# A change to a kernel

A Trainium2 kernel in raw Bass. Each change is traced through the code before it is run; then its result is given, and at the end why.

## The inputs

From the reference program:

~~~python
D_MODEL = 1024
BATCH = 1
SEQ = 1024
DEPTH = 1
DEC_BATCH = 8
DEC_SEQ = 16
PAST_LEN = 256
CHUNK = 64
MIX_W = D_MODEL // 2
HEAD_DIM = 64
LRU_BLOCKS = MIX_W // HEAD_DIM
LRU_BD = MIX_W // LRU_BLOCKS
LRU_CONV = 4
LRU_C = 8.0
SWA_HEADS = MIX_W // HEAD_DIM
SWA_KV = max(1, SWA_HEADS // 4)
WINDOW = 128
WINDOW_CHUNKS = WINDOW // CHUNK
RWKV_HEADS = MIX_W // HEAD_DIM
RWKV_HD = HEAD_DIM
W_LORA = 64
A_LORA = 64
G_LORA = 128
RWKV_COLS = 3 * MIX_W + W_LORA + A_LORA + G_LORA
RWKV_SPLITS = [MIX_W, 2 * MIX_W, 3 * MIX_W, 3 * MIX_W + W_LORA, 3 * MIX_W + W_LORA + A_LORA]
N_BRANCH = 3
SWA_COLS = (SWA_HEADS + 2 * SWA_KV) * HEAD_DIM
IN_COLS = 2 * MIX_W + SWA_COLS + RWKV_COLS + N_BRANCH * D_MODEL
IN_SPLITS = [MIX_W, 2 * MIX_W, 2 * MIX_W + SWA_COLS, 2 * MIX_W + SWA_COLS + RWKV_COLS]
N_MEM = 256
X_HEADS = 4
X_HD = D_MODEL // X_HEADS
D_FF = 11 * D_MODEL // 4
FFN_CONV = 3
RMS_EPS = 1e-6
GN_EPS = 64e-5
NEG = -1e30
~~~

The reference program's inputs, by name, type and shape:

~~~text
x_prompt: float32 [1, 1024, 1024]
x_sample: float32 [8, 16, 1024]
mem_prompt: float32 [1, 256, 1024]
state_lru_conv: float32 [1, 8, 3, 512]
state_lru_h: float32 [1, 8, 512]
cache_swa_k: float32 [1, 8, 128, 2, 64]
cache_swa_v: float32 [1, 8, 128, 2, 64]
state_rwkv_shift: float32 [1, 8, 1, 1792]
state_rwkv: float32 [1, 8, 8, 64, 64]
cache_mem_k: float32 [1, 8, 256, 4, 256]
cache_mem_v: float32 [1, 8, 256, 4, 256]
state_ffn_conv: float32 [1, 8, 2, 5632]
norm_mix: float32 [1, 1024]
w_in: float32 [1, 1024, 6656]
b_gate: float32 [1, 3, 1024]
lru_conv_w: float32 [1, 4, 512]
lru_conv_b: float32 [1, 512]
lru_gate_w: float32 [1, 2, 8, 64, 64]
lru_gate_b: float32 [1, 2, 512]
lru_lambda: float32 [1, 512]
swa_sink: float32 [1, 8]
rwkv_mu: float32 [1, 1792]
rwkv_w0: float32 [1, 512]
rwkv_w2: float32 [1, 64, 512]
rwkv_a0: float32 [1, 512]
rwkv_a2: float32 [1, 64, 512]
rwkv_g2: float32 [1, 128, 512]
rwkv_k_k: float32 [1, 512]
rwkv_k_a: float32 [1, 512]
rwkv_r_k: float32 [1, 8, 64]
rwkv_ln_w: float32 [1, 512]
rwkv_ln_b: float32 [1, 512]
w_branch: float32 [1, 3, 512, 1024]
w_out: float32 [1, 1024, 1024]
norm_x: float32 [1, 1024]
norm_mem: float32 [1, 1024]
w_xq: float32 [1, 1024, 1024]
w_mem_kv: float32 [1, 1024, 2048]
w_xo: float32 [1, 1024, 1024]
norm_ffn: float32 [1, 1024]
w_up: float32 [1, 1024, 5632]
ffn_conv_w: float32 [1, 3, 5632]
w_down: float32 [1, 2816, 1024]
norm_final: float32 [1024]
~~~

## The kernel

This version passes the check below. Parts that the changes do not touch are left out, as marked.

~~~python
from contextlib import ExitStack
import numpy as np
import concourse.bass as bass
from concourse import mybir
F32 = mybir.dt.float32
F32R = mybir.dt.float32r
ALU = mybir.AluOpType
ACT = mybir.ActivationFunctionType
AX = mybir.AxisListType
P = 128
D = 1024
KD = D // P
SEQ = 1024
NB, NS = 8, 16
T = SEQ + NB * NS
TC = 384
NTC = T // TC
TT = T // P
MIX = 512
KM = MIX // P
NH, HD = 8, 64
CH = 64
NCH = SEQ // CH
FF = 2816
KF = FF // P
# ... lines 26 to 29 left out
DEC = float(np.exp(-0.5))
# ... lines 31 to 36 stand in the diff
       ("norm_mem", 8), ("norm_ffn", 8), ("ffn_conv_w", 132), ("norm_final", 8)]
# ... lines 38 to 44 left out
def shape_masks():
# ... lines 46 to 60 left out
    col = np.arange(KM * P)[None, :] + np.zeros((P, 1), int)
# ... lines 62 to 69 left out
MROWS = MRESET + TC + P
# ... lines 71 to 82 stand in the diff
    def sb(self, name, shape, dt=F32):
        return self.ctx.enter_context(self.nc.sbuf_tensor(f"{self.name}_{name}", shape, dt))
    def banks(self, n=8):
        return [self.ctx.enter_context(self.nc.psum_tensor(f"{self.name}_bank{i}", [P, 512], F32)) for i in range(n)]
    def sem(self, name):
        if name not in self.sems:
            self.sems[name] = self.nc.alloc_semaphore(f"{self.name}_{name}")
        return self.sems[name]
class Units:
    def __init__(self, st, tag, tiles):
        self.tiles = tiles
        self.raw = [st.sb(f"{tag}_raw{s}", [P, KD, P]) for s in range(2)]
        self.lo, self.hi = ([st.sb(f"{tag}_{n}{s}", [P, KD, P], F32R) for s in range(2)] for n in ("lo", "hi"))
        self.arrived = [st.sem(f"{tag}_w_arrived{s}") for s in range(2)]
        self.rounded, self.rest = st.sem(f"{tag}_w_rounded"), st.sem(f"{tag}_w_rest")
        self.ready, self.used = st.sem(f"{tag}_unit_ready"), st.sem(f"{tag}_unit_used")
        units = sorted((slots[0], slots[1], j, col, n) for j, (_, _, parts) in enumerate(tiles) for col, n, slots in parts)
        self.units = [(j, col, n) for _, _, j, col, n in units]
        self.half_at = {s: (u, i) for u, unit in enumerate(units) for i, s in enumerate(unit[0:2])}
        self.first = [parts[0][2][0] for _, _, parts in tiles]
        self.last = [parts[-1][2][1] for _, _, parts in tiles]
        self.closed_by = [max(u for u, unit in enumerate(self.units) if unit[0] == j) + 1 for j in range(len(tiles))]
        self.hi_at = {min(self.last[j - 2] + 2, self.first[j] - 2): j for j in range(2, len(tiles))}
        self.lo_at = {s + 1: j for s, j in self.hi_at.items()}
        self.load_at = {s: j + 2 for s, j in self.lo_at.items() if j + 2 < len(tiles)}
# ... lines 108 to 110 left out
    def load(self, eng, j):
        if j >= 2:
            eng.wait_ge(self.rest, j - 1)
        eng.dma_start(self.raw[j % 2][:], self.tiles[j][0]).then_inc(self.arrived[j % 2], 16)
    def split_hi(self, act, j):
        act.wait_ge(self.arrived[j % 2], 16 * (j // 2 + 1))
        if j >= 2:
            act.wait_ge(self.ready, self.closed_by[j - 2])
        act.copy(self.hi[j % 2][:], self.raw[j % 2][:]).then_inc(self.rounded, 1)
    def split_lo(self, dve, j):
        dve.wait_ge(self.rounded, j + 1)
        dve.tensor_tensor(self.lo[j % 2][:], self.raw[j % 2][:], self.hi[j % 2][:].bitcast(F32), ALU.subtract).then_inc(self.rest, 1)
    def bank(self, u, banks):
        return banks[u % len(banks)][:, 0:self.units[u][2]]
    def half(self, pe, slot, operands, banks, x_ready=None):
        if slot not in self.half_at:
            return
        u, second = self.half_at[slot]
        j, col, n = self.units[u]
        xh, xl = operands[self.tiles[j][1]]
# ... lines 131 to 152 left out
    def __init__(self, st, env, io, banks, turned, weighted):
        self.st, self.io, self.banks, self.ident = st, io, banks, env["mask"]("ident")
        self.turned, self.weighted = turned, weighted
        ring = lambda count, name, shape: [st.sb(f"{name}{i}", shape) for i in range(count)]
        self.q, self.k, self.v = ring(self.RING, "q", [P, 4, CH]), ring(self.RING, "k", [P, 2, P]), ring(self.RING, "v", [P, P])
        self.x, self.stat, self.vt = ring(3, "scores", [P, 4, P]), ring(3, "stat", [P, 6, 4]), ring(3, "v_t", [P, P])
        self.pt, self.ob = st.sb("probs_t", [P, 4, P]), ring(2, "attended", [P, 4, CH])
        self.sink, self.sinkq, self.nsink = st.sb("sink", [P, NH]), st.sb("sink_of_row", [P, 4]), st.sb("sink_negated", [P, 4])
# ... lines 161 to 164 left out
        _, nk = self.keys(c)
# ... lines 166 to 170 left out
    def load(self, sp, c):
        S, zt, s = self.st.sem, self.io["z"], c % self.RING
        lo, nk = self.keys(c)
        if c >= self.RING:
            sp.wait_ge(S("scores"), c - self.RING + 1)
        keys = slice(lo, lo + nk)
        arrived = S(f"chunk_in{s}")
        sp.dma_start(self.q[s][:], zt[Z_Q:Z_K, :, c * CH:(c + 1) * CH].rearrange("n p t -> p n t")).then_inc(arrived, 16)
        sp.dma_start(self.k[s][:, 0, 0:nk], zt[Z_K, :, keys]).then_inc(arrived, 16)
        for b in range(2):
            sp.dma_start(self.k[s][64 * b:64 * b + 64, 1, 0:nk], zt[Z_K, 64 - 64 * b:128 - 64 * b, keys]).then_inc(arrived, 16)
        sp.dma_start(self.v[s][:, 0:nk], zt[Z_V, :, keys]).then_inc(arrived, 16)
    def score(self, pe, c):
        S, s = self.st.sem, c % self.RING
# ... lines 185 to 188 left out
        _, nk = self.keys(c)
# ... lines 190 to 194 left out
        S = self.st.sem
        _, nk = self.keys(c)
# ... lines 197 to 203 left out
        S = self.st.sem
        _, nk = self.keys(c)
# ... lines 206 to 214 left out
        S, x, z = self.st.sem, self.x[c % 3], self.stat[c % 3]
        _, nk = self.keys(c)
# ... lines 217 to 225 left out
        S = self.st.sem
# ... lines 227 to 231 left out
        S = self.st.sem
        _, nk = self.keys(c)
# ... lines 234 to 238 left out
        S = self.st.sem
# ... lines 240 to 242 left out
        S = self.st.sem
# ... lines 244 to 251 left out
        S, z = self.st.sem, self.stat[c % 3]
# ... lines 253 to 265 left out
        S, x, z = self.st.sem, self.x[c % 3], self.stat[c % 3]
        _, nk = self.keys(c)
# ... lines 268 to 276 left out
        S = self.st.sem
# ... lines 278 to 284 left out
        banks, GB = [bank(f"dense{i}") for i in range(4)], [bank(f"gate{i}") for i in range(2)]
        SUMS = GB[0]
        S, sb = st.sem, st.sb
        dense, xh, xl, rs = env["dense"], env["xh"], env["xl"], env["rs"]
        vec, masks = env["vec"], env["masks"]
        V = lambda n, k: vec[:, VAT[n] + k:VAT[n] + k + 1]
        cols = lambda c: slice(c * TC, (c + 1) * TC)
# ... lines 292 to 316 left out
        at = lambda times, slot: [f for f in sorted(times) if times[f] == slot]
# ... lines 318 to 678 left out
        S = st.sem
        sb = st.sb
        two = lambda name, shape: [sb(f"{name}{i}", shape) for i in range(2)]
        vec, ident, head = env["vec"], env["mask"]("ident"), env["mask"]("head")
        V = lambda n, k: vec[:, VAT[n] + k:VAT[n] + k + 1]
        wide = lambda n, k: V(n, k).broadcast_to([P, TC])
        dense, rs = env["dense"], env["rs"]
        START, END = env["slots"]["prepare"]
        z_tiles = {j: Z_Q + i for i, j in enumerate(j for j in range(len(dense.tiles)) if START <= dense.first[j] < END and dense.tiles[j][1] == "x")}
        units = {s + 1: u for s, (u, second) in dense.half_at.items() if second and START <= s < END}
        ring_of = {u: i for i, u in enumerate(sorted(units.values()))}
# ... lines 690 to 711 left out
        at = lambda times, h: [x for x in sorted(times) if times[x] == h]
# ... lines 713 to 783 left out
                    pool.tensor_copy(env["decay_end"][:, f, c * TC // CH:(c * TC + n) // CH], d[:, CH - 1:n:CH]).then_inc(S("decay_end"), 1)
                    if n < TC:
                        pool.tensor_copy(env["decay_end"][:, f, NCH:], d[:, n + NS - 1::NS]).then_inc(S("decay_end_sample"), 1)
# ... lines 787 to 1024 left out
    def __init__(self, st, env, io, banks):
        self.st, self.io, self.banks, self.ident = st, io, banks, env["mask"]("ident")
        sb, NK = st.sb, self.NK
        self.q, self.k, self.v = sb("q_all", [P, 4, NB * NS]), sb("k_new", [P, 2, T - SEQ + P]), sb("v_new", [P, T - SEQ + P])
        self.qs = sb("q_by_sample", [P, NB, 4, NS])
        self.sink, self.ob = sb("sink_of_line", [P, 1]), sb("attended_sample", [P, 4, NB * NS])
        self.kc, self.vc = sb("k_sample", [P, 2, NB, NK]), sb("v_sample", [NK, NB, P])
        self.x, self.stat, self.pt = sb("scores_sample", [P, NB, NK + 1]), sb("stat_sample", [P, 3, NB]), sb("probs_t_sample", [NK, NB, P])
# ... lines 1033 to 1035 left out
    def sem(self, name):
        return self.st.sem("sample_" + name)
    def load(self, eng):
        S, io, zt = self.sem, self.io, self.io["z"]
        eng.dma_start(self.q[:], zt[Z_Q:Z_K, :, SEQ:T].rearrange("n p t -> p n t")).then_inc(S("qkv_in"), 16)
        eng.dma_start(self.k[:, 0], zt[Z_K, :, SEQ - P:T]).then_inc(S("qkv_in"), 16)
        for b in range(2):
            eng.dma_start(self.k[64 * b:64 * b + 64, 1], zt[Z_K, 64 - 64 * b:128 - 64 * b, SEQ - P:T]).then_inc(S("qkv_in"), 16)
        eng.dma_start(self.v[:], zt[Z_V, :, SEQ - P:T]).then_inc(S("qkv_in"), 16)
        eng.dma_start(self.sink[:], io["sink_lines"]).then_inc(S("qkv_in"), 16)
        eng.dma_start(self.kc[:, :, :, NS:self.NK], io["swa_k"]).then_inc(S("cache_in"), 16)
        eng.dma_start(self.vc[NS:self.NK], io["swa_v"]).then_inc(S("cache_in"), 16)
    def store_caches(self, eng):
        S, io = self.sem, self.io
# ... lines 1050 to 1054 left out
        S = self.sem
# ... lines 1056 to 1058 left out
        S, q, k = self.sem, self.q, self.k
# ... lines 1060 to 1065 left out
        S = self.sem
# ... lines 1067 to 1071 left out
        S = self.sem
# ... lines 1073 to 1076 left out
        S, NK = self.sem, self.NK
# ... lines 1078 to 1093 left out
        S, NK, x, z = self.sem, self.NK, self.x, self.stat
# ... lines 1095 to 1105 left out
        S = self.sem
# ... lines 1107 to 1109 left out
        S, NK, x, z = self.sem, self.NK, self.x, self.stat
# ... lines 1111 to 1117 left out
        S, NK = self.sem, self.NK
# ... lines 1119 to 1123 left out
        S, NK = self.sem, self.NK
# ... lines 1125 to 1127 left out
        S = self.sem
# ... lines 1129 to 1135 left out
        S = self.sem
# ... lines 1137 to 1140 left out
def stage_windows(nc, env, io):
    with Stage(nc, "windows") as st:
# ... lines 1143 to 1145 left out
        S, sb = st.sem, st.sb
        dense, ms = env["dense"], env["mem_rs"]
# ... lines 1148 to 1152 left out
        units = {s + 1: u for s, (u, second) in dense.half_at.items() if second and START <= s < END}
# ... lines 1154 to 1158 left out
        at = lambda times, h: [x for x in sorted(times) if times[x] == h]
        with nc.Block() as block:
# ... lines 1161 to 1189 left out
                sp.wait_ge(sample.sem("stored"), 16 * 4)
# ... lines 1191 to 1236 left out
            def _(pe):
                operands = {"mem": (env["mem_hi"], env["mem_lo"])}
                for h in SLOTS:
# ... lines 1240 to 1252 left out
                        sample.turn(pe, h - TURN)
# ... lines 1254 to 1260 stand in the diff
        OUT, NRM = bank("attended"), bank("norm")
# ... lines 1262 to 1265 left out
        dense, rs = env["dense"], env["rs"]
        START, END = env["slots"]["delta"]
# ... lines 1268 to 1274 stand in the diff
        KBt = two("K_B_tok", [P, 2, W4])
# ... lines 1276 to 1287 left out
        OT = two("o", t4)
        X, U = st.sb("X", [P, W4]), st.sb("U", [P, W4])
        dev2 = dev = st.sb("dev", t4)
        Sx, Stmp = st.sb("state", half), st.sb("state_sum", half)
        S0c = keys[:].rearrange("p q w n t -> p (q w n t)").rearrange("p (n b v) -> p n b v", n=KM, b=NB)
        LAST = TT - 1
        X0T, O0 = (AR[(LAST + 1) % 3][:, :, w, :] for w in range(2))
        S = st.sem
        mask, vec = env["mask"], env["vec"]
# ... lines 1297 to 1316 left out
        with nc.Block() as block:
            @block.sync
            def _(eng):
# ... lines 1320 to 1333 left out
                def load_bonus(n):
                    if n:
                        eng.wait_ge(S("branch_out"), n)
                    for w in range(2):
# ... lines 1338 to 1344 stand in the diff
                    if h - 2 in emptied_at:
                        store_gates(emptied_at[h - 2])
                def store_gates(u):
# ... lines 1348 to 1359 stand in the diff
                        load_bonus(n)
                    for q in range(9):
                        fill(r, q, dense_at)
                    if 1 <= r + 1 < TT:
                        load_tokens(r + 1)
                    if r + 2 < TT:
                        load_tile(r + 2)
# ... lines 1367 to 1386 stand in the diff
            @block.scalar
            def _(act):
# ... lines 1389 to 1393 left out
                def sigmoid(u):
                    act.wait_ge(dense.used, u + 1)
# ... lines 1396 to 1404 left out
                def copy_l(t):
# ... lines 1406 to 1408 left out
                    for s in range(2):
                        act.copy(LL[:, s].rearrange("p w n t -> p (w n t)"), INV[:, s, :]).then_inc(S("L"), 1)
                def deviation2(n):
                    act.wait_ge(S("centred"), n + 1)
                    act.activation(dev2[:], OT[n % 2][:], ACT.Square).then_inc(S("dev2"), 1)
                def deviation(n):
                    act.wait_ge(S("var"), n + 1)
                    act.activation(flat(dev[:]), NRM[:], ACT.Sqrt, scale=1.0 / HD, bias=env["eps"][:, 1:2]).then_inc(S("dev"), 1)
# ... lines 1417 to 1423 stand in the diff
                    for ct in range(KM):
                        o = OT[n % 2][:, ct]
                        act.activation(o, o, ACT.Identity, scale=vb1("rwkv_ln_w", ct), bias=vb1("rwkv_ln_b", ct)).then_inc(S("affine"), 1)
                for r in ROUNDS:
# ... lines 1428 to 1474 left out
                    for q in (12, 13, 14):
# ... lines 1476 to 1481 stand in the diff
# ... lines 1482 to 1486 left out
                def dense_at(h):
                    if h in emptied_at:
                        empty(emptied_at[h])
                    if h in dense.lo_at:
                        dense.split_lo(dve, dense.lo_at[h])
                def empty(u):
                    _, col, n = dense.units[u]
# ... lines 1494 to 1500 stand in the diff
                    tt(by_head(X[rows(c), :]), XU[rows(c), :, 0:KM * HD].rearrange("p s (n v) -> p s n v", n=KM),
                       by_head(Z1[b % 2][rows(c), :]), ALU.add).then_inc(S("X_added"), 1)
                def new_state(b, c):
                    n = 2 * b + c
                    dve.wait_ge(S("S_update"), n + 1)
# ... lines 1506 to 1508 left out
                    tt(Sx[:], Stmp[:], env["decay_end"][:, :, n:n + 1].broadcast_to(half), ALU.mult).then_inc(S("state"), 1)
# ... lines 1510 to 1537 left out
                def mask_rows(part, src):
                    if part:
                        dve.wait_ge(S("S_update"), NCH + 1)
                    else:
                        dve.wait_ge(S("U_copied"), NCH + 1)
                    for s in range(NB):
                        dve.tensor_scalar(Um[:, s, :], src[:], env["sample_rows"][:, s:s + 1], None, ALU.mult).then_inc(S("row_masked"), 1)
                def sample_attended(b):
                    dve.wait_ge(S("O_part"), NCH + 1)
                    dve.wait_ge(S("X0T_copied"), 4)
                    dve.wait_ge(S(f"out_stored{b % 2}"), 16 * (b // 2))
                    for c, src in enumerate((OUT[:], XU[:, 0, :])):
                        part = src.rearrange("p (n t) -> p n t", n=KM)[:, :, chunk(c)]
                        tt(OT[b % 2][:, :, chunk(c)], part, O0[:, :, chunk(c)], ALU.add).then_inc(S("o_sample"), 1)
                def sample_state():
                    dve.wait_ge(S("S_update"), NCH + 2)
                    for ct, src in enumerate((INV[:, 0], INV[:, 1], NRM[:], XU[:, 1])):
                        bk = src.rearrange("p (b v) -> p b v", b=NB)
                        link(tt(S0c[:, ct], S0c[:, ct], bk, ALU.add))
                        tt(S0c[:, ct], S0c[:, ct], env["decay_end"][:, ct, NCH:].rearrange("p (b o) -> p b o", o=1).broadcast_to([P, NB, HD]),
                           ALU.mult).then_inc(S("state_sample"), 1)
                for r in ROUNDS:
# ... lines 1560 to 1637 left out
                        merge(t, 4)
# ... lines 1639 to 1644 stand in the diff
                operands = {"x": (env["xh"], env["xl"])}
# ... lines 1646 to 1648 left out
                col = lambda p, n=HD: slice(p * n, (p + 1) * n)
# ... lines 1650 to 1854 left out
    def __init__(self, st, tag, tiles, uses, raw, split):
        self.tiles, self.raw, self.hi, self.lo = tiles, raw[0], split[0], split[1]
        self.raw_of, self.split_of = raw[1], split[2]
        self.upto = [sum(uses[:j + 1]) for j in range(len(uses))]
        self.before_raw, self.before_split, self.turn = [], [], []
        for j in range(len(tiles)):
            same = [i for i in range(j) if self.raw_of(i) == self.raw_of(j)]
            self.before_raw.append(same[-1] if same else None)
            self.turn.append(len(same) + 1)
            same = [i for i in range(j) if self.split_of(i) == self.split_of(j)]
            self.before_split.append(same[-1] if same else None)
        self.arrived = [st.sem(f"{tag}_w_arrived{s}") for s in range(len(self.raw))]
        self.rounded, self.rest, self.done = st.sem(f"{tag}_w_rounded"), st.sem(f"{tag}_w_rest"), st.sem(f"{tag}_unit_done")
    def load(self, eng, j):
        if j >= len(self.tiles):
            return
        (src, kt), r = self.tiles[j], self.raw_of(j)
        if self.before_raw[j] is not None:
            eng.wait_ge(self.rest, self.before_raw[j] + 1)
        eng.dma_start(self.raw[r][:, 0:kt], src).then_inc(self.arrived[r], 16)
    def split_hi(self, act, j):
        if j >= len(self.tiles):
            return
        kt, r, s = self.tiles[j][1], self.raw_of(j), self.split_of(j)
        act.wait_ge(self.arrived[r], 16 * self.turn[j])
        if self.before_split[j] is not None:
            act.wait_ge(self.done, self.upto[self.before_split[j]])
        act.copy(self.hi[s][:, 0:kt], self.raw[r][:, 0:kt]).then_inc(self.rounded, 1)
    def split_lo(self, dve, j):
        if j >= len(self.tiles):
            return
        kt, r, s = self.tiles[j][1], self.raw_of(j), self.split_of(j)
        dve.wait_ge(self.rounded, j + 1)
        dve.tensor_tensor(self.lo[s][:, 0:kt], self.raw[r][:, 0:kt], self.hi[s][:, 0:kt].bitcast(F32), ALU.subtract).then_inc(self.rest, 1)
    def multiply(self, pe, j, bank, operand, k0, start, stop, before=None):
# ... lines 1890 to 1904 left out
R1_AT, R2_AT, PIECES_AT, W_AT, RS_AT, KEPT_AT, SMALL_AT, LATE_KIB = 0, 72, 144, 169.5, 193.5, 198, 202, 206.5
R2_CHUNK = 24
W_MORE_AT = R2_AT + 2 * R2_CHUNK + 12
class Late(Stage):
    def __init__(self, nc, name, base):
        super().__init__(nc, name)
        self.base = base
    def at(self, kib, name, shape, dt=F32):
        return self.nc.alloc_sbuf_tensor_at(f"{self.name}_{name}", shape, dt, offset=self.base + int(kib * 1024))
def late_weights(late):
    part = lambda n, kib, dt: late.at(kib, f"w_{n}", [P, KD, P], dt)
    raw = [part("raw0", W_AT, F32), part("raw1", W_AT + 4, F32), part("raw2", W_MORE_AT, F32)]
    hi = [part("hi0", W_AT + 8, F32R), part("hi1", W_AT + 16, F32R), part("hi2", W_MORE_AT + 4, F32R)]
    lo = [part("lo0", W_AT + 12, F32R), part("lo1", W_AT + 20, F32R), part("lo2", W_MORE_AT + 8, F32R)]
# ... lines 1919 to 1925 stand in the diff
    order = [(kind, f) for f in range(KD) for kind in (0, 1)] + [(2, f) for f in range(KD)] + [("out", f) for f in range(KD)]
    Q_ORDER = (2, 0, 1)
    units = [(kind, f, c) for kind, f in order for c in range(NTC)] + [("q", f, c) for c in Q_ORDER for f in range(KD)]
    tile_of = [n // NTC for n in range(len(order) * NTC)] + [len(order) + i for i in range(NTC * KD)]
    at = {key: n for n, key in enumerate(units)}
# ... lines 1931 to 1933 left out
    LAST = qu(KD)
    weight = lambda kind, f: (io["w_out"][f], KD) if kind == "out" else (io["w_branch"][kind * KD + f], KM)
    tiles = [weight(kind, f) for kind, f in order] + [(io["w_xq"][f], KD) for c in Q_ORDER for f in range(KD)]
    ring = lambda j: j % 2 if j < qt(KD) else (0, 1, 2)[(j - qt(KD)) % 3]
    raws, hi, lo = env["late_weights"]
    W = Weights(st, "w", tiles, [NTC] * len(order) + [1] * (NTC * KD), (raws, ring), (hi, lo, ring))
# ... lines 1940 to 1943 left out
    INS, OUTS_, RAWS = 5, 3, 6
    pieces = st.at(PIECES_AT, "pieces", [P, INS + OUTS_ + 3 + RAWS, TC])
    ins, outs = (lambda i: pieces[:, i % INS]), (lambda o: pieces[:, INS + o % OUTS_])
    tmp, raw = (lambda i: pieces[:, INS + OUTS_ + i % 3]), (lambda r: pieces[:, INS + OUTS_ + 3 + r % RAWS])
    roots = st.at(RS_AT, "rs", [P, NTC, TC])
    sq, sumsq, rs = tmp, (lambda c: raw(c)), (lambda c: roots[:, c])
    masks = env["late_masks"]
    ident, ones = masks[:, 0:P], masks[:, P:2 * P]
# ... lines 1952 to 1979 left out
    dense = lambda n: banks[bank_no[n]][:, 0:TC]
# ... lines 1981 to 1994 left out
    operand_of = {0: lambda k, c: (R1[:, k, cols(c)], R1[:, KM + k, cols(c)]), 1: lambda k, c: (R1[:, 2 * KM + k, cols(c)], R1[:, 3 * KM + k, cols(c)]),
                  2: lambda k, c: (R2[:, c, k], R2[:, c, KM + k]), "out": lambda k, c: (R1[:, k, cols(c)], R1[:, KD + k, cols(c)]),
                  "q": lambda k, c: (R2[:, c, k], R2[:, c, KD + k])}
    branch_no = lambda br, c, k: br * NTC * KM + c * KM + k
    branch = [(br, c, k) for br in range(3) for c in range(NTC) for k in range(KM)]
    SPLIT_AT = {-1: branch[0:4], 0: branch[4:8], 1: branch[8:12], 2: branch[12:16], 3: branch[16:20], 4: branch[20:24]}
# ... lines 2001 to 2005 left out
    def emptied(eng, n):
        kind, f, c = units[n]
        if kind == "q":
# ... lines 2009 to 2020 stand in the diff
                sp.wait_ge(S("taken"), i - INS + 1)
            if what == "partial":
                n = out_no(1, f, c)
                sp.wait_ge(S(f"stored{n % OUTS_}"), 16 * (n // OUTS_ + 1))
            src = {"gate": lambda: io["gates"][f, :, cols(c)], "partial": lambda: io["partial"][:, f, cols(c)],
# ... lines 2026 to 2035 left out
        def load_group(g):
# ... lines 2037 to 2043 left out
            for j in range(NB // 2):
# ... lines 2045 to 2047 left out
# ... lines 2048 to 2059 stand in the diff
            if n >= 2 and units[n - 2][0] in (1, "out"):
# ... lines 2061 to 2065 left out
            if opens(n):
                if n == LAST:
                    sp.wait_ge(W.done, through(KD - 1))
# ... lines 2069 to 2075 stand in the diff
                sp.dma_start(kv[:, KD:], io["kv"][:, KD:]).then_inc(S("values_in"), 16)
        for i in range(KD + 3, 2 * KD + 5):
            W.load(sp, qt(i))
# ... lines 2079 to 2102 left out
    def gpsimd(pool):
        pool.wait_ge(S("branch_rest"), len(branch))
        for n in range(at["out", 0, 0], Q0):
# ... lines 2106 to 2110 left out
            else:
                pool.wait_ge(S("added"), i - 2)
                pool.tensor_tensor(sumsq(c), sumsq(c), sq(i), ALU.add).then_inc(S("added"), 1)
# ... lines 2114 to 2118 left out
# ... lines 2119 to 2128 stand in the diff
                act.wait_ge(W.done, at[2, 0, 0])
            act.copy(R1[:, f, cols(c)], tmp(c)).then_inc(S("merged_rounded"), 1)
        def output_row(f, c):
# ... lines 2132 to 2136 left out
            act.activation(R2[:, c, f], outs(n), ACT.Copy, scale=V("norm_x", f)).then_inc(S("x_rounded"), 1)
            if i >= 3:
                act.wait_ge(S("added"), i - 2)
# ... lines 2140 to 2146 stand in the diff
            act.copy(v[:, m, f:f + 512], banks[5 + n % 2][:]).then_inc(S("v_copied"), 1)
        def exponentials(u):
            act.wait_ge(S("centred"), u + 1)
            act.activation(s_[u % 3][:], s_[u % 3][:], ACT.Exp, scale=SC).then_inc(S("exp"), 1)
        def copy_probs(u):
            act.wait_ge(S("probs_turned"), u + 1)
            for n in range(2):
                act.copy(pt[:, 2 * n:2 * n + 2].rearrange("p h m t -> p (h m t)"), banks[2 + n][:]).then_inc(S("probs_t"), 1)
# ... lines 2155 to 2184 left out
        def copy_samples():
            i = len(out_no_of)
            r = i % 2
            act.wait_ge(S(f"out_stored{r}"), 16 * (i // 2))
            for n in range(2):
                act.wait_ge(S("samples_turned"), n + 1)
                act.copy(o[r][:, 4 * n:4 * n + 4], dt_(n)).then_inc(S("out_copied"), 1)
            act.wait_ge(S("out_copied"), 2 * i + 2)
            act.dma_start(io["xo"][:, :, SEQ:T], o[r][:]).then_inc(S(f"out_stored{r}"), 16)
# ... lines 2194 to 2207 stand in the diff
            elif kind == "out":
                output_row(f, c)
            if n - 1 in SUMS_AT:
                root(SUMS_AT[n - 1])
# ... lines 2212 to 2264 left out
    def vector(dve, ffn_step):
        tt, stt = dve.tensor_tensor, dve.scalar_tensor_tensor
        steps = [0]
        def link(ins):
            steps[0] += 1
# ... lines 2270 to 2280 stand in the diff
            if n >= OUTS_:
                dve.wait_ge(S(f"stored{n % OUTS_}"), 16 * (n // OUTS_))
        def inverse(c):
            i = SUMMED.index(c)
            dve.wait_ge(S("root"), i + 1)
            dve.reciprocal(rs(c), rs(c)).then_inc(S("inverse"), 1)
# ... lines 2287 to 2362 left out
        def first_rest(u):
            t = UNIT_TILE[u]
            if t == 0:
                dve.wait_ge(S("added"), KD * NTC)
                dve.wait_ge(S("summed"), NTC)
            for n in range(2):
# ... lines 2369 to 2377 stand in the diff
                    operand_lo(n - 2)
                    inverse(2)
                    empty(n - 1)
                else:
                    empty(n - 1)
# ... lines 2383 to 2389 stand in the diff
                inverse(SUMS_AT[n - 2])
        W.split_lo(dve, qt(10))
        empty_q(8)
        W.split_lo(dve, qt(11))
# ... lines 2394 to 2444 left out
    def tensor(pe, ffn_step):
        def sums(c):
            i = SUMMED.index(c)
            pe.wait_ge(S("masks_in"), 16)
# ... lines 2449 to 2455 stand in the diff
                emptied(pe, before_in_bank[n])
            before = None
            if f == 0:
                name, count = {0: ("branch_rest", lambda k: branch_no(0, c, k)), 1: ("branch_rest", lambda k: branch_no(1, c, k)),
                               2: ("branch_rest", lambda k: branch_no(2, c, k)), "out": ("merged_rest", lambda k: row(k, c)),
                               "q": ("x_rest", lambda k: row(k, c))}[kind]
                before = lambda k: pe.wait_ge(S(name), count(k) + 1)
# ... lines 2463 to 2616 left out
        weigh(8)
# ... lines 2618 to 2624 stand in the diff
    def unit(key, ws):
        units.append(key)
        tiles_of.append(range(len(tiles), len(tiles) + len(ws)))
        tiles.extend(ws)
    for c in range(NTC):
        for f in range(KD):
            unit(("xo", c, f, 0), [(io["w_xo"][f], KD)])
        for p in range(KF):
            for s in range(2):
                unit(("up", c, p, s), [(io["w_up"][p + s * KF], KD)])
        for f in range(KD):
            unit(("down", c, f, 0), [(io["w_down"][f][:, k0:k0 + n, :], n) for k0, n in PARTS])
    return units, tiles_of, tiles
def ffn_programs(st, mix, banks, env, io):
    SUMS = banks[7]
    S, vec = st.sem, env["vec"]
    V = lambda n, k: vec[:, VAT[n] + k:VAT[n] + k + 1]
    units, tiles_of = env["ffn_units"]
    N = len(units)
    at = {key: n for n, key in enumerate(units)}
    done_at = lambda n: tiles_of[n][-1] + 1
    W, E = env["ffn_weights"], env["ffn_operands"]
    h_at = lambda part, k: 1.5 * k if part == "hi" else 33 + 1.5 * k if k < 12 else 84 + 1.5 * (k - 12)
    H = [[st.at(h_at(part, k), f"h_{part}{k}", [P, TC], F32R) for k in range(KF)] for part in ("hi", "lo")]
    XT = st.at(52, "xt", [P, KD, TC])
    RAW = 4
    raw = st.at(102, "raw", [P, RAW, TC])
    spare = raw[:].rearrange("p n t -> p (n t)")
    state = spare[:, 0:2 * KF * NB * 2].rearrange("p (f b k) -> p f b k", f=2 * KF, k=2)
# ... lines 2654 to 2663 left out
    sq, sumsq, rs = rows("square", SMALL_AT + 1.5, SMALL_AT + 3), rows("sum", PIECES_AT + 24, 130), rows("rs", 99, 100.5)
    ones = env["late_masks"][:, P:2 * P]
    padded = lambda x: x[:, 2 + BODY:PAD].rearrange("p (b s) -> p b s", b=NB)
    by_sample = lambda x: x.rearrange("p (b s) -> p b s", b=NB)
    cols = lambda c: slice(c * TC, (c + 1) * TC)
# ... lines 2669 to 2671 left out
    dense = lambda n: banks[bank_no[n]][:, 0:TC]
# ... lines 2673 to 2965 left out
    def tensor(pe):
# ... lines 2967 to 3003 left out
# ... lines 3004 to 3013 stand in the diff
            def _(sp):
                load_row, step, finish = ffn["sync"](sp)
                mix["sync"](sp, load_row, step)
# ... lines 3017 to 3051 left out
def input_tiles(st, in_tiles, start, io):
# ... lines 3053 to 3064 left out
    for i in range(2 * KD):
        if i < early:
            part = (begin + 36 + 2 * i, begin + 37 + 2 * i)
        elif i < early + held:
            part = (after + 2 * (i - early), after + 2 * (i - early) + 1)
        else:
            part = (after + CARRY + 4 * (i - early - held), after + CARRY + 4 * (i - early - held) + 2)
# ... lines 3072 to 3074 left out
    for i, f in enumerate(range(Z_G, Z_N)):
        tiles.append((io["w_in"][f], "x", three(begin + 6 * i)))
    slots["delta"] = (begin, begin + 6 * (Z_N - Z_G))
    return Units(st, "win", tiles), slots
def hybrid_stream_step(nc, io):
# ... lines 3080 to 3104 stand in the diff
               "sample_rows": masks[:, MROWS:MHEADS],
               "heads_of": lambda f: masks[:, MHEADS + f * NH:MHEADS + (f + 1) * NH],
               "heads_to": lambda f: masks[0:NH, MHEADS + KM * NH + f * P:MHEADS + KM * NH + (f + 1) * P]}
        pairs = [(kind, f) for g in range(KM) for kind, f in (("rw", 2 * g), ("rw", 2 * g + 1), ("lx", g), ("ly", g))]
        env["in_tiles"] = pairs + [("rw", f) for f in range(2 * KM, NRW)]
        start = {"rw": Z_RW, "lx": Z_LX, "ly": Z_LY}
# ... lines 3111 to 3117 stand in the diff
                env["mem_hi"], env["mem_lo"] = (hold(f"mem_{n}", [P, KD, NMEM], F32R) for n in ("hi", "lo"))
                env["mem_rs"] = hold("mem_rs", [P, NMEM], F32)
                env["carried"] = [early.enter_context(nc.psum_tensor(f"carried{i}", [P, 512], F32)) for i in range(2)]
# ... lines 3121 to 3124 left out
def lay_out(i):
    c = np.ascontiguousarray
    feat = lambda x: c(x.T.reshape(-1, P, x.shape[0]).transpose(1, 0, 2))
    tiles = lambda w: c(w.reshape(w.shape[0] // P, P, w.shape[1] // P, P).transpose(2, 1, 0, 3))
# ... lines 3129 to 3189 left out
~~~

## The check

Each version is built for the chip and then run in the instruction-level simulator with its race detector on. The run must end, and the outputs must be finite and agree with the reference within bounds. A version can fail by a data race, a semaphore race, a deadlock, NaN or inf, wrong values, a read of memory that it has not written, or a refusal by the build. The simulator fills memory that was never written with NaN and refuses most reads of bytes that still belong to an earlier tile.

## Change 1, to the kernel above

~~~diff
--- before.py
+++ after.py
@@ -31,6 +31,7 @@
 Z_LX, Z_LY, Z_Q, Z_K, Z_V, Z_RW, Z_G, Z_N = 0, 4, 8, 12, 13, 14, 28, 52
 NRW = Z_G - Z_RW
 CARRY = 4
+GATES = 3
 VEC = [("norm_mix", 8), ("b_gate", 24), ("lru_conv_w", 16), ("lru_conv_b", 4), ("lru_gate_b", 8),
        ("lru_lambda", 4), ("rwkv_mu", 14), ("rwkv_w0", 4), ("rwkv_a0", 4), ("rwkv_k_k", 4),
        ("rwkv_k_a", 4), ("rwkv_r_k", 4), ("rwkv_ln_w", 4), ("rwkv_ln_b", 4), ("norm_x", 8),
@@ -71,12 +72,15 @@
 MHEADS = MROWS + NB
 MW = MHEADS + KM * (NH + P)
 class Stage:
-    def __init__(self, nc, name):
-        self.nc, self.name, self.ctx, self.sems = nc, name, ExitStack(), {}
+    def __init__(self, nc, name, within=None):
+        self.nc, self.name, self.ctx, self.sems, self.within = nc, name, ExitStack(), {}, within
     def __enter__(self):
         self.ctx.__enter__()
         return self
     def __exit__(self, *e):
+        if self.within:
+            self.within.sems |= {f"{self.name}_{n}": sem for n, sem in self.sems.items()}
+            return self.ctx.__exit__(*e)
         self.nc.clear_and_free_semaphores(list(self.sems.values()))
         self.nc.all_engine_barrier()
         return self.ctx.__exit__(*e)
@@ -1254,7 +1258,8 @@
                     if h in (WEIGH, WEIGH + 1):
                         sample.weigh(pe, h - WEIGH)
 def stage_delta(nc, env, io):
-    with Stage(nc, "delta") as st:
+    late, first = env["late"], env["late_first"]
+    with Stage(nc, "delta", env["shared"]) as st:
         two_banks = lambda name: st.ctx.enter_context(nc.psum_tensor(f"{st.name}_{name}", [P, 2, 512], F32))
         bank = lambda name: st.ctx.enter_context(nc.psum_tensor(f"{st.name}_{name}", [P, 512], F32))
         INV, XU = two_banks("inverse"), two_banks("solve")
@@ -1268,7 +1273,6 @@
         gate_tile = {j: i for i, j in enumerate(j for j in range(len(dense.tiles)) if START <= dense.first[j])}
         emptied_at = {s + 1: u for s, (u, second) in dense.half_at.items() if second and START <= s < END}
         ring_of = {u: i for i, u in enumerate(sorted(emptied_at.values()))}
-        GATES = 3
         gates = [st.sb(f"gates{i}", [P, TC]) for i in range(GATES)]
         AR = [st.sb(f"AR_{i}", [P, KM, 2, P]) for i in range(3)]
         Vt = [st.sb(f"V_tok_{i}", [P, W4]) for i in range(3)]
@@ -1338,7 +1342,7 @@
                         eng.dma_start(BG[:, w], io["features"][4 + w, :, :, n * P:(n + 1) * P]).then_inc(S("bonus_in"), 16)
                 def store_branch(n):
                     eng.wait_ge(S("branch_out"), n + 1)
-                    eng.dma_start(io["branch"][2, :, :, n * P:(n + 1) * P], OT[n % 2][:]).then_inc(S(f"out_stored{n % 2}"), 16)
+                    eng.dma_start(io["branch"][2, :, :, n * P:(n + 1) * P], OT[n % 2][:]).then_inc(late.sem(f"delta_out_stored{n % 2}"), 16)
                 def dense_at(h):
                     if h in dense.load_at:
                         dense.load(eng, dense.load_at[h])
@@ -1348,12 +1352,15 @@
                     j, col, n = dense.units[u]
                     i = ring_of[u]
                     eng.wait_ge(S("gates"), i + 1)
-                    eng.dma_start(io["gates"][gate_tile[j], :, col:col + n], gates[i % GATES][:]).then_inc(S(f"gates_stored{i % GATES}"), 16)
+                    eng.dma_start(io["gates"][gate_tile[j], :, col:col + n], gates[i % GATES][:]).then_inc(late.sem(f"delta_gates_stored{i % GATES}"), 16)
                 load_tile(0)
                 load_tokens(0)
                 load_tile(1)
                 for r in ROUNDS:
                     n = r - 2
+                    if n == LAST:
+                        eng.wait_ge(S("S_update"), NCH + 2)
+                        first["sync"](eng)
                     if is_tile(n - 1):
                         store_branch(n - 1)
                     if is_tile(n):
@@ -1367,20 +1374,16 @@
                     if r == LAST:
                         eng.wait_ge(S("KG"), TT)
                         eng.dma_start(S0c, io["s0"]).then_inc(S("state0_in"), 16)
+                    if r == LAST + 2:
+                        store_branch(LAST)
+                        eng.wait_ge(S("state"), NCH)
+                        eng.dma_start(io["o_state_p"], Sx[:]).then_inc(late.sem("delta_states_stored"), 16)
+                        eng.wait_ge(S("state_sample"), KM)
+                        eng.dma_start(io["o_state_s"], S0c).then_inc(late.sem("delta_states_stored"), 16)
                     for q in range(9, 15):
                         fill(r, q, dense_at)
                 for h in range(END, END + 3):
                     dense_at(h)
-                store_branch(LAST)
-                eng.wait_ge(S("state"), NCH)
-                eng.dma_start(io["o_state_p"], Sx[:]).then_inc(S("stored"), 16)
-                eng.wait_ge(S("state_sample"), KM)
-                eng.dma_start(io["o_state_s"], S0c).then_inc(S("stored"), 16)
-                eng.wait_ge(S("stored"), 16 * 2)
-                for slot in range(GATES):
-                    eng.wait_ge(S(f"gates_stored{slot}"), 16 * (len(ring_of) // GATES))
-                for slot in range(2):
-                    eng.wait_ge(S(f"out_stored{slot}"), 16 * ((TT + 1 - slot) // 2))
             @block.gpsimd
             def _(pool):
                 pool.memset(Sx[:], 0.0).then_inc(S("state_zero"), 1)
@@ -1417,7 +1420,7 @@
                 def attended(b):
                     act.wait_ge(S("O_part"), 2 * b + 2)
                     if b >= 2:
-                        act.wait_ge(S(f"out_stored{b % 2}"), 16 * (b // 2))
+                        act.wait_ge(late.sem(f"delta_out_stored{b % 2}"), 16 * (b // 2))
                     act.copy(flat(OT[b % 2][:]), OUT[:]).then_inc(S("o"), 1)
                 def affine(n):
                     act.wait_ge(S("normed"), n + 1)
@@ -1476,6 +1479,8 @@
                         fill(r, q, dense_at)
                 for h in range(END, END + 2):
                     dense_at(h)
+                act.wait_ge(dense.used, len(dense.units))
+                first["scalar"](act)
             @block.vector
             def _(dve):
                 steps = [0]
@@ -1494,7 +1499,7 @@
                     i = ring_of[u]
                     dve.wait_ge(dense.ready, u + 1)
                     if i >= GATES:
-                        dve.wait_ge(S(f"gates_stored{i % GATES}"), 16 * (i // GATES))
+                        dve.wait_ge(late.sem(f"delta_gates_stored{i % GATES}"), 16 * (i // GATES))
                     tt(gates[i % GATES][:], dense.bank(u, dense_banks), rs[:, col:col + n], ALU.mult).then_inc(dense.used, 1)
                 def add_x(b, c):
                     dve.wait_ge(S("X"), 2 * b + c + 1)
@@ -1639,6 +1644,7 @@
                     for q in (13, 14):
                         fill(r, q, dense_at)
                 dense_at(END)
+                first["vector"](dve)
             @block.tensor
             def _(pe):
                 mm_ = lambda *a, **k: pe.matmul(*a, skip_group_check=True, **k)
@@ -1919,7 +1925,6 @@
     return raw, hi, lo
 def mix_programs(st, banks, env, io):
     NBK = 7
-    SUMS = banks[NBK]
     S, vec = st.sem, env["vec"]
     V = lambda n, k: vec[:, VAT[n] + k:VAT[n] + k + 1]
     cols = lambda c: slice(c * TC, (c + 1) * TC)
@@ -2009,12 +2014,34 @@
             eng.wait_ge(S("q"), n - Q0 + 1)
         else:
             eng.wait_ge(S("taken"), piece_of[units[n]] + 1)
+    def load_branch(sp, br, c, k):
+        r = branch_no(br, c, k)
+        if r >= RAWS:
+            sp.wait_ge(S("branch_rest"), r - RAWS + 1)
+        sp.dma_start(raw(r), io["branch"][br, :, k, cols(c)]).then_inc(S(f"branch_in{r % RAWS}"), 16)
+    def branch_hi(act, br, c, k):
+        r = branch_no(br, c, k)
+        act.wait_ge(S(f"branch_in{r % RAWS}"), 16 * (r // RAWS + 1))
+        act.copy(operand_of[br](k, c)[0], raw(r)).then_inc(S("branch_rounded"), 1)
+    def branch_lo(dve, br, c, k):
+        r = branch_no(br, c, k)
+        dve.wait_ge(S("branch_rounded"), r + 1)
+        hi, lo = operand_of[br](k, c)
+        dve.tensor_tensor(lo, raw(r), hi.bitcast(F32), ALU.subtract).then_inc(S("branch_rest"), 1)
+    def first_sync(sp):
+        W.load(sp, 0)
+        for b in branch[0:6]:
+            load_branch(sp, *b)
+        W.load(sp, 1)
+    def first_scalar(act):
+        W.split_hi(act, 0)
+        for b in SPLIT_AT[-1]:
+            branch_hi(act, *b)
+    def first_vector(dve):
+        W.split_lo(dve, 0)
+        for b in SPLIT_AT[-1]:
+            branch_lo(dve, *b)
     def sync(sp, load_row, ffn_step):
-        def load_branch(br, c, k):
-            r = branch_no(br, c, k)
-            if r >= RAWS:
-                sp.wait_ge(S("branch_rest"), r - RAWS + 1)
-            sp.dma_start(raw(r), io["branch"][br, :, k, cols(c)]).then_inc(S(f"branch_in{r % RAWS}"), 16)
         def load_piece(i):
             what, f, c = incoming[i]
             if i >= INS:
@@ -2048,12 +2075,10 @@
                 else:
                     src, dst = io["mem_v"][b][:, :, half * D // 2:(half + 1) * D // 2], slot[:].rearrange("p (m f) -> p m f", m=2)
                 sp.dma_start(dst, src).then_inc(S(f"group_in{r}"), 16)
-        W.load(sp, 0)
-        for b in branch[0:6]:
-            load_branch(*b)
-        W.load(sp, 1)
         for b in branch[6:12]:
-            load_branch(*b)
+            load_branch(sp, *b)
+        for name, count in env["delta_stores"]:
+            sp.wait_ge(S(name), count)
         sp.dma_start(masks[:], io["masks"][:, 0:2 * P]).then_inc(S("masks_in"), 16)
         loaded = 0
         for n in range(LAST + 1):
@@ -2069,7 +2094,7 @@
                 W.load(sp, tile_of[n] + 2)
             for b in branch[12 + 4 * n:16 + 4 * n] if n < 3 else branch[20 + n:21 + n]:
                 if n < 3 or n >= 4:
-                    load_branch(*b)
+                    load_branch(sp, *b)
             if n == qu(1):
                 sp.wait_ge(W.done, OUT_DONE)
                 sp.dma_start(kv[:, 0:KD], io["kv"][:, 0:KD]).then_inc(S("keys_in"), 16)
@@ -2119,10 +2144,6 @@
         for a in range(2):
             pool.tensor_copy(qm[:, :, a::2, a * NS:(a + 1) * NS], per_sample[:, :, a::2]).then_inc(S("q_masked"), 1)
     def scalar(act, ffn_step):
-        def branch_hi(br, c, k):
-            r = branch_no(br, c, k)
-            act.wait_ge(S(f"branch_in{r % RAWS}"), 16 * (r // RAWS + 1))
-            act.copy(operand_of[br](k, c)[0], raw(r)).then_inc(S("branch_rounded"), 1)
         def merged_hi(f, c):
             act.wait_ge(S("taken"), piece_of[2, f, c] + 2)
             if f == 0 and c == 0:
@@ -2140,7 +2161,7 @@
             act.activation(sq(i), outs(n), ACT.Square).then_inc(S("squared"), 1)
         def root(c):
             act.wait_ge(S("summed"), SUMMED.index(c) + 1)
-            act.activation(rs(c), SUMS[:, 0:TC], ACT.Sqrt, scale=1.0 / D, bias=env["eps"][:, 0:1]).then_inc(S("root"), 1)
+            act.activation(rs(c), banks[NBK][:, 0:TC], ACT.Sqrt, scale=1.0 / D, bias=env["eps"][:, 0:1]).then_inc(S("root"), 1)
         def copy_values(n):
             m, f = n // 2, (n % 2) * 512
             act.wait_ge(S("v_turned"), n + 1)
@@ -2194,14 +2215,11 @@
         def split_first(j):
             act.wait_ge(W.done, through(21 + j))
             FW.split_hi(act, j)
-        W.split_hi(act, 0)
-        for b in SPLIT_AT[-1]:
-            branch_hi(*b)
         for n in range(LAST + 1):
             if opens(n):
                 W.split_hi(act, tile_of[n] + 1)
             for b in SPLIT_AT.get(n, []):
-                branch_hi(*b)
+                branch_hi(act, *b)
             kind, f, c = units[n - 1] if n else (None, 0, 0)
             if kind == 2:
                 merged_hi(f, c)
@@ -2270,11 +2288,6 @@
             ins.then_inc(S("dve_step"), 1)
             dve.wait_ge(S("dve_step"), steps[0])
         up = lambda x: x.rearrange("p (h o) -> p h o", o=1).broadcast_to([P, XH, NMEM])
-        def branch_lo(br, c, k):
-            r = branch_no(br, c, k)
-            dve.wait_ge(S("branch_rounded"), r + 1)
-            hi, lo = operand_of[br](k, c)
-            tt(lo, raw(r), hi.bitcast(F32), ALU.subtract).then_inc(S("branch_rest"), 1)
         def taken(i):
             dve.wait_ge(S(f"piece_in{i % INS}"), 16 * (i // INS + 1))
         def free_out(n):
@@ -2369,9 +2382,8 @@
                 dve.wait_ge(S("first_rounded"), 2 * t + n + 1)
                 hi, lo = (e[:, 4 * n:4 * n + 4, t * P:(t + 1) * P] for e in E[0])
                 tt(lo, dt_(n), hi.bitcast(F32), ALU.subtract).then_inc(S("first_rest"), 1)
-        W.split_lo(dve, 0)
-        for b in SPLIT_AT[-1]:
-            branch_lo(*b)
+        for slot in range(2):
+            dve.wait_ge(S(f"delta_out_stored{slot}"), dict(env["delta_stores"])[f"delta_out_stored{slot}"])
         for n in range(LAST + 1):
             if n:
                 if n - 1 == Q0:
@@ -2383,7 +2395,7 @@
                     if n >= 2:
                         operand_lo(n - 2)
             for b in SPLIT_AT.get(n, []):
-                branch_lo(*b)
+                branch_lo(dve, *b)
             if opens(n):
                 W.split_lo(dve, tile_of[n] + 1)
             if n - 2 in SUMS_AT and n - 2 != Q0:
@@ -2449,7 +2461,7 @@
             pe.wait_ge(S("added"), (KD - 1) * NTC + c + 1)
             if i:
                 pe.wait_ge(S("root"), i)
-            pe.matmul(SUMS[:, 0:TC], ones, sumsq(c), start=True, stop=True).then_inc(S("summed"), 1)
+            pe.matmul(banks[NBK][:, 0:TC], ones, sumsq(c), start=True, stop=True).then_inc(S("summed"), 1)
         def multiply(n):
             kind, f, c = units[n]
             if before_in_bank[n] is not None:
@@ -2618,7 +2630,8 @@
         ffn_step(6)
         turn_samples()
         ffn_step(7)
-    return {"sync": sync, "gpsimd": gpsimd, "scalar": scalar, "vector": vector, "tensor": tensor}
+    first = {"sync": first_sync, "scalar": first_scalar, "vector": first_vector}
+    return first, {"sync": sync, "gpsimd": gpsimd, "scalar": scalar, "vector": vector, "tensor": tensor}
 PARTS = [(0, 8), (8, 8), (16, 6)]
 def ffn_units(io):
     units, tiles, tiles_of = [], [], []
@@ -3004,10 +3017,10 @@
         return step, lambda: sums("down", NTC - 1)
     return {"sync": sync, "gpsimd": gpsimd, "scalar": scalar, "vector": vector, "tensor": tensor}
 def stage_late(nc, env, io):
-    base = env["late_base"]
-    with Late(nc, "mix", base) as st, Late(nc, "ffn", base) as fst:
-        banks = [st.ctx.enter_context(nc.psum_tensor(f"late_bank{i}", [P, 512], F32)) for i in range(8)]
-        mix, ffn = mix_programs(st, banks, env, io), ffn_programs(fst, st, banks, env, io)
+    mix, banks = env["mix"], env["late_banks"]
+    with env["late"] as st, Late(nc, "ffn", env["late_base"]) as fst:
+        banks += [st.ctx.enter_context(nc.psum_tensor(f"late_bank{i}", [P, 512], F32)) for i in range(8)]
+        ffn = ffn_programs(fst, st, banks, env, io)
         N = len(env["ffn_units"][0])
         with nc.Block() as block:
             @block.sync
@@ -3080,25 +3093,30 @@
     for name, shape in SCRATCH.items():
         io[name] = nc.dram_tensor(f"scratch_{name}", shape, F32, kind="Internal").ap() if name not in io else io[name]
     with nc.sbuf_tensor("vec", [P, NVEC], F32) as vec, nc.sbuf_tensor("eps", [P, 2], F32) as eps:
+        env = {"vec": vec, "eps": eps}
+        with nc.sbuf_tensor("late_place", [P, int(LATE_KIB * 256)], F32):
+            env["late_base"] = nc.sbuf_base - int(LATE_KIB * 1024)
+        shared = Late(nc, "ffn_shared", env["late_base"])
+        units, tiles_of, tiles = ffn_units(io)
+        env["ffn_units"] = units, tiles_of
+        raw, hi, lo = env["late_weights"] = late_weights(shared)
+        three = lambda j: (j + 1) % 3
+        env["ffn_weights"] = Weights(shared, "w", tiles, [1] * len(tiles), (raw, three), (hi, lo, three))
+        env["ffn_operands"] = [[shared.at(kib, f"x_{part}{n}", [P, KD, TC], F32R) for kib, part in zip(places, ("hi", "lo"))]
+                               for n, places in enumerate(((PIECES_AT, PIECES_AT + 12), (108, 72)))]
+        env["late_masks"] = shared.at(SMALL_AT, "masks", [P, 2 * P])
+        env["late"], env["late_banks"] = Late(nc, "mix", env["late_base"]), []
+        env["delta_stores"] = [(f"delta_gates_stored{i}", 16 * NTC * (Z_N - Z_G) // GATES) for i in range(GATES)] + \
+            [(f"delta_out_stored{i}", 16 * ((TT + 1 - i) // 2)) for i in range(2)] + [("delta_states_stored", 16 * 2)]
+        first, env["mix"] = mix_programs(env["late"], env["late_banks"], env, io)
         with nc.sbuf_tensor("masks", [P, MW], F32) as masks:
-            branches(nc, io, vec, eps, masks)
-        env = {"vec": vec, "eps": eps}
-        with nc.sbuf_tensor("late", [P, int(LATE_KIB * 256)], F32):
-            env["late_base"] = nc.sbuf_base - int(LATE_KIB * 1024)
-            with Late(nc, "ffn_shared", env["late_base"]) as shared:
-                units, tiles_of, tiles = ffn_units(io)
-                env["ffn_units"] = units, tiles_of
-                raw, hi, lo = env["late_weights"] = late_weights(shared)
-                three = lambda j: (j + 1) % 3
-                env["ffn_weights"] = Weights(shared, "w", tiles, [1] * len(tiles), (raw, three), (hi, lo, three))
-                env["ffn_operands"] = [[shared.at(kib, f"x_{part}{n}", [P, KD, TC], F32R) for kib, part in zip(places, ("hi", "lo"))]
-                                       for n, places in enumerate(((PIECES_AT, PIECES_AT + 12), (108, 72)))]
-                env["late_masks"] = shared.at(SMALL_AT, "masks", [P, 2 * P])
-                stage_late(nc, env, io)
-def branches(nc, io, vec, eps, masks):
+            branches(nc, io, vec, eps, masks, env["late"], first)
+        with nc.sbuf_tensor("late", [P, int(LATE_KIB * 256)], F32), shared:
+            stage_late(nc, env, io)
+def branches(nc, io, vec, eps, masks, late, first):
     with ExitStack() as ctx:
         sb = lambda n, s: ctx.enter_context(nc.sbuf_tensor(n, s, F32))
-        env = {"vec": vec, "masks": masks, "eps": eps,
+        env = {"vec": vec, "masks": masks, "eps": eps, "late": late, "late_first": first,
                "mask": lambda n: masks[:, MASKS.index(n) * P:(MASKS.index(n) + 1) * P],
                "squares": lambda n, k: masks[:, MSQ + SQUARES.index(n) * CH:MSQ + (SQUARES.index(n) + k) * CH],
                "resets": [masks[:, MRESET:MRESET + TC], masks[:, MRESET + TC:MROWS]],
@@ -3111,7 +3129,7 @@
         with nc.sbuf_tensor("x_hi", [P, KD, T], F32R) as xh, nc.sbuf_tensor("x_lo", [P, KD, T], F32R) as xl, \
                 nc.sbuf_tensor("x_rs", [P, T], F32) as rs, nc.sbuf_tensor("decay_end", [P, KM, NCH + NB], F32) as ends, \
                 Stage(nc, "win") as shared:
-            env |= {"xh": xh, "xl": xl, "rs": rs, "decay_end": ends}
+            env |= {"xh": xh, "xl": xl, "rs": rs, "decay_end": ends, "shared": shared}
             env["dense"], env["slots"] = input_tiles(shared, env["in_tiles"], start, io)
             with ExitStack() as early:
                 hold = lambda n, shape, dt: early.enter_context(nc.sbuf_tensor(n, shape, dt))
~~~

### Trace

1. The diff, in order.
- `GATES = 3` moves to module level.
- `Stage` gains `within`: on exit its semaphores go to an outer stage's `sems`, with no clear and no barrier.
- `stage_delta` takes `late`, `first` and `env["shared"]`.
- `store_branch` now increments `late.sem("delta_out_stored{0,1}")`; `store_gates` now increments `late.sem("delta_gates_stored{0..2}")`.
- Delta sync at `n == LAST` waits on `S_update` and runs `first["sync"]`. The state stores move to `r == LAST + 2` and use `delta_states_stored`; the final waits are removed.
- Act `attended` and DVE `empty` wait on the renamed semaphores. Act and DVE end with `first["scalar"]` and `first["vector"]`.
- `mix_programs`: `SUMS` becomes `banks[NBK]`; the branch helpers are lifted out; sync and DVE wait on `delta_stores`; a pair is returned.
- `stage_late` and the top level place late tensors over the branch memory through `late_place`.

2. Names of the semaphores. `sem` does `self.sems[name] = self.nc.alloc_semaphore(f"{self.name}_{name}")`, keyed per stage object. In delta, `S = st.sem` with stage name "delta", so `S("out_stored0")` is held in delta's dictionary. `late.sem("delta_out_stored0")` is held in the dictionary of `Late(nc, "mix", ...)` and allocated as `mix_delta_out_stored0`. These are two distinct semaphores. The merge in `__exit__` only puts delta's own semaphores into `shared.sems` for the later clear; it ties neither to the other.

3. Gates ring. Unit i is stored with +16 on `delta_gates_stored{i % 3}`. The DVE waits `16 * (i // GATES)` on the same `late.sem` name. For i = 0..2 there is no wait; i = 3 waits for 16 on slot 0; i = 71 waits for 16*23 = 368 on slot 2. The total units are NTC * 24 = 72, so each slot ends at 16*24 = 384, and `delta_stores` has 16*3*24//3 = 384. Producer and consumer agree.

4. Branch output ring, producer. `store_branch(n)` for n = 0..8 (TT = 9, LAST = 8) alternates slots. Slot 0 gets tiles 0, 2, 4, 6, 8, which is 80; slot 1 gets 1, 3, 5, 7, which is 64. `delta_stores` has 16*((10 - i)//2) = 80 and 64, which agrees. Every printed increment now goes to `late.sem(f"delta_out_stored{n % 2}")`.

5. Branch output ring, consumers. Who reuses an `OT` slot? `attended(b)` on Act copies `OUT` into `OT[b % 2]`, and its wait is renamed: b = 2 waits for 16 on slot 0, b = 7 waits for 48 on slot 1. These close.

The sample tile is written by the DVE instead, in `sample_attended(b)`, which lies between the hunks at 1494 and 1639 and is not altered:
`dve.wait_ge(S(f"out_stored{b % 2}"), 16 * (b // 2))`.
The sample tile is b = LAST = 8, so it waits for delta's own `out_stored0` to reach 16 * 4 = 64.

6. Does anything still raise that semaphore? Its printed increment was in `store_branch`, and the diff replaces it there. The old end-of-stage wait `16 * ((TT + 1 - slot) // 2)` equalled exactly the nine stores, so before the change no other increment belonged to the count. After the change `S("out_stored0")` is allocated by the wait itself and stays at 0. The call site is in a left-out part, but the sample tile has no other printed route into `OT`: `o_sample` comes only from here, and `S_update` runs to NCH + 2 for the samples. For the earlier tiles `OT` is filled by `attended`.

7. Consequence on the DVE. Its stream is in order, so it stops at that wait in tile 8's attended step, whatever the schedule. `o_sample` is never raised, so the centring, variance and `affine` for tile 8 do not come. `branch_out` does not reach 9, so sync blocks in `store_branch(LAST)` at `eng.wait_ge(S("branch_out"), n + 1)`. No other engine can supply the 64, so the wait can never be met.

8. The other new waits, briefly. Does sync's `S_update >= NCH + 2` at r = 10 come too early for something the DVE needs? It precedes `store_branch(7)`, whereas the sample part needs only slot 0's tile 6, stored at n = 7. By the ring counts that part is not circular. `first_sync` loads branch pieces 0 to 5 with r < RAWS = 6, so `load_branch` needs no wait on `branch_rest`.

9. New early memory. `raw(r)` lies at 144 + 16.5 KiB and above from the late base, the weight buffers at 169.5 KiB, and the branch operands at R1 from 0, over the masks and `x_hi`. Act waits for `dense.used` to reach all units before `first_scalar`, which closes the input operands. Whether the masks and the delta buffers beneath the raws are dead then rests on allocations and call sites left out. The sizes cannot be formed, so this stays an open possibility.

10. Other late uses. `banks` is an empty list when `mix_programs` is built and is filled by `banks +=` in `stage_late`; `banks[NBK]` is read only inside the program functions, after the fill. The early programs use no bank. The late DVE now waits on `delta_out_stored` before its later branch splits, and sync waits on all the stores, which covers the removed waits.

11. Weighing. The early overlay in step 9 could be a race, but it is only possible, and the accesses that would race come at or after tile 8. The missed rename in `sample_attended` is certain on every schedule: a wait for 64 on a semaphore left at 0. The run is expected to stop there, or to be reported as a deadlock.

Verdict before the run: it deadlocks (chance of passing: 3 in 100).

### Result

The version deadlocked.

~~~text
DeadlockException: Deadlock detected!
simulate(): machine quiescent with 49 timeline(s) still parked — deadlock:
  core 0 I-14609: parked on SemWait { wait: SyncWait { sync_type: semaphore, id: 117, ant_name: Some("win_win_unit_used"), wait_mode: sem_ge_imm, wait_value: Some(161), wait_reg: None }, receive_overhead_ns: 29 }
  cor
~~~

## Trying a fix

Steps 5 to 7 found it. `win_win_unit_used` is `dense.used`, raised in delta by the DVE's `empty`; a reader at 161, likely `sigmoid`, starves behind the stopped DVE. The message is cut before the DVE's own wait. `sample_attended` must read the counter that `store_branch` raises.

~~~diff
--- before.py
+++ after.py
@@ -1551,5 +1551,5 @@
                     dve.wait_ge(S("O_part"), NCH + 1)
                     dve.wait_ge(S("X0T_copied"), 4)
-                    dve.wait_ge(S(f"out_stored{b % 2}"), 16 * (b // 2))
+                    dve.wait_ge(late.sem(f"delta_out_stored{b % 2}"), 16 * (b // 2))
                     for c, src in enumerate((OUT[:], XU[:, 0, :])):
                         part = src.rearrange("p (n t) -> p n t", n=KM)[:, :, chunk(c)]
~~~

Tile 8 waits for 64 on slot 0, which the stores of tiles 0, 2, 4 and 6 supply; the fifth store, to 80, follows the wait through `branch_out`. No other printed wait keeps an old name. The deadlock may have hidden a race of the early loads at `n == LAST` with branch memory, or a cycle through the earlier `store_branch(LAST)`. Both rest on left-out lines and seem less likely than a pass. Chance of passing: 84 in 100.

The patched version passed the check.

The pass confirms that the wait in `sample_attended` was the fault and that it hid no second one the check reports. The patch cures it with no order beyond what the old wait meant to give, keeps the whole change, and leaves no other printed delta wait to mend. `T = SEQ + NB * NS` makes tile 8 the sample tile, but the call of `sample_attended` is left out, and that `sigmoid` was the waiter at 161 is a guess at left-out lines; the patched version was not run on a chip.

## Why change 1 failed

The rule comes from the code: a `wait_ge` needs increments of that same semaphore, and `sem` keeps one dictionary per stage object. Before the change `store_branch`, `attended` and `sample_attended` all used delta's own dictionary, so one count served them. A chip would hang too (not run): the Trainium skill's page "Debugging Trainium Hangs" lists unsatisfiable semaphore waits as a cause of hangs.

The trace in hindsight. Steps 5 and 6 decided it. The counts 384, 80, 64, 368 and 48 recompute.

Step 7 goes too far in "sync blocks in `store_branch(LAST)`": in the same round sync first meets `eng.wait_ge(S("S_update"), NCH + 2)`, and the order of the DVE and PE calls behind that count is left out, so where sync parks is not settled. That `sample_attended` is called with `b` = 8 rests on a left-out call site. Step 9's "over the masks and `x_hi`" is partly a guess, since lines that set the size of the masks are left out. The patched version keeps that overlay and passed, which settles the doubt for the simulator only.

To carry over. When a semaphore's increments move to another stage's dictionary, look up every wait on the old name, including those in functions that the diff does not touch, and check that each still has the increments that its count needs.
